# A change to a kernel

A Trainium2 kernel in raw Bass. Each change is traced through the code before it is run; then its result is given, and at the end why.

## The inputs

From the reference program:

~~~python
D_MODEL = 1024
BATCH = 1
SEQ = 512
DEPTH = 2
DEC_BATCH = 8
DEC_SEQ = 4
PAST_LEN = 1024
PAGE_SIZE = 128
N_A_LAYERS = DEPTH // 2
N_B_LAYERS = DEPTH - N_A_LAYERS
CHUNK = 128
A_WIDTH = 3 * D_MODEL // 4
A_GROUPS = 4
A_GROUP_DIM = A_WIDTH // A_GROUPS
MEM_TOKENS = 256
MEM_HEADS = 4
MEM_HEAD_DIM = 64
MEM_WIDTH = MEM_HEADS * MEM_HEAD_DIM
HEAD_DIM = 64
NSA_HEADS = A_WIDTH // HEAD_DIM
NSA_KV_HEADS = 4
GQA_GROUP = NSA_HEADS // NSA_KV_HEADS
NSA_WIDTH = NSA_HEADS * HEAD_DIM
KV_WIDTH = NSA_KV_HEADS * HEAD_DIM
N_BRANCH = 3
CMP_BLOCK = 32
CMP_STRIDE = 16
CMP_RATIO = CMP_BLOCK // CMP_STRIDE
CMP_HIDDEN = 2 * HEAD_DIM
SEL_BLOCK = 64
SEL_TOPK = 16
WINDOW = 512
SEL_Q_BLOCK = 32
ROPE_THETA = 500000.0
ROPE_DIM = HEAD_DIM // 4
D_FF = 4 * D_MODEL
DEEPNORM_ALPHA = (2.0 * DEPTH) ** 0.25
DEEPNORM_BETA = (8.0 * DEPTH) ** -0.25
LN_EPS = 1e-5
NEG = -1e30
FORCE_BONUS = 1e4
kernel_name = "yoco_gmlp_nsa_memory_decoder_step"
~~~

The reference program's inputs, by name, type and shape:

~~~text
x_prompt: float32 [1, 512, 1024]
x_sample: float32 [8, 4, 1024]
cache_cmp_kv: float32 [80, 128, 2, 4, 64]
cache_slc_kv: float32 [80, 128, 2, 4, 64]
cache_win_kv: float32 [8, 512, 2, 4, 64]
cache_mem_kv: float32 [2, 8, 256, 2, 4, 64]
page_table: int32 [8, 8]
mem_prompt: float32 [1, 256, 1024]
w_in_a: float32 [1, 1024, 1792]
ln_v_g: float32 [1, 768]
ln_v_b: float32 [1, 768]
w_spatial: float32 [1, 4, 128, 128]
b_spatial: float32 [1, 4, 128]
w_out_a: float32 [1, 1024, 1024]
w_in_b: float32 [1, 1024, 1060]
w_out_b: float32 [1, 1024, 1024]
w_kv_shared: float32 [1024, 1536]
cmp_pe: float32 [32, 2, 64]
w_phi1: float32 [32, 2, 64, 128]
w_phi2: float32 [2, 128, 64]
w_mem_kv: float32 [2, 1024, 512]
ln1_g: float32 [2, 1024]
ln1_b: float32 [2, 1024]
ln2_g: float32 [2, 1024]
ln2_b: float32 [2, 1024]
w_up: float32 [2, 1024, 4096]
w_down: float32 [2, 4096, 1024]
~~~

## The kernel

This version passes the check below. Parts that the changes do not touch are left out, as marked.

~~~python
from contextlib import ExitStack
import numpy as np
import concourse.bass as bass
from concourse import mybir
F32 = mybir.dt.float32
F32R = mybir.dt.float32r
I32 = mybir.dt.int32
ACT = mybir.ActivationFunctionType
ALU = mybir.AluOpType
AX = mybir.AxisListType.X
P = 128
D = 1024
KD = D // P
SEQ, NB, DEC = 512, 8, 4
SAMP = NB * DEC
TOK = SEQ + SAMP
HALF = TOK // 2
NQT = SEQ // P
NT = NQT + 1
AW = 768
KA = AW // P
HD = 64
NH, NG, GQ = 12, 4, 3
FF = 4096
MEM = 256
PAST, PAGE = 1024, 128
# ... lines 27 to 36 left out
C_ID, C_ONE, C_CAUS, C_CMP, C_VAL = 0, 128, 256, 768, 896
C_COS, C_SIN, C_NEW, C_WIN = 897, 937, 977, 1037
C_OV, C_SUMR, C_J, C_BD, C_REP, C_K8, C_K16, C_EPS, C_MIX = 1041, 1055, 1103, 1117, 1125, 1157, 1158, 1159, 1160
NCONST = 1160
SLOT = 2048
def shape_constants():
# ... lines 43 to 53 left out
    for j in range(NQT + 1):
        pos = (P * j + p if j < NQT else PAST + p % DEC).astype(np.float32)
# ... lines 56 to 74 left out
def weight_slots(w):
# ... lines 76 to 82 left out
    def down(m, half, tile):
        rows = m[half * FF // 2:(half + 1) * FF // 2, tile * P:(tile + 1) * P]
# ... lines 85 to 105 left out
T_OUTB = T_INB + 25
T_MLP1 = T_OUTB + 8
def build(nc, w, o, scratch):
    with ExitStack() as ctx:
        base = [(nc.sbuf_base + 31) // 32 * 32]
        def sb(name, shape, dt=F32, at=None):
            size = int(np.prod(shape[1:])) * 4
            if at is None:
                at = base[0]
                base[0] += (size + 31) // 32 * 32
            addr[name] = at
            return nc.alloc_sbuf_tensor_at(name, shape, dt, offset=at)
        addr = {}
        def sem(name):
            return ctx.enter_context(nc.semaphore(name))
        ps = ctx.enter_context(nc.psum_tensor("ps", [P, 8, 512], F32))
        cst = sb("cst", [P, NCONST])
        resid = sb("resid", [P, KD, TOK])
        XPAD = KD * TOK + 96
        x_hi = sb("x_hi", [P, XPAD], F32R)
        x_lo = sb("x_lo", [P, XPAD], F32R)
        w_raw = sb("w_raw", [P, 2, SLOT])
        w_hi = sb("w_hi", [P, 2, SLOT], F32R)
        w_lo = sb("w_lo", [P, 2, SLOT], F32R)
        arena = sb("arena", [P, 2 * 16 * TOK])
# ... lines 131 to 133 left out
        walt = sb("walt", [P, 4 * SLOT], F32, at=addr["w_hi"])
# ... lines 135 to 149 left out
        pages_s = sb("pages_s", [P, NB], I32)
        rows_s = sb("rows_s", [P, NB], I32)
        q_bd = sb("q_bd", [P, 2, NB, QROWS])
        o_s = sb("o_s", [P, KD, SAMP])
        stat = sb("stat", [P, 64])
        lnbuf = sb("lnbuf", [P, 8 * TOK], F32, at=addr["sum1"])
        assert addr["tmp"] + 2 * TOK * 4 == addr["sum1"] + 8 * TOK * 4
        q_k_hi = sb("q_k_hi", [P, 5120], F32R, at=addr["arena"])
        masks_r = sb("masks_r", [P, 512], F32R, at=addr["arena"] + 4 * 5120)
        q_t_lo = sb("q_t_lo", [P, KA, TOK], F32R, at=addr["arena"] + 4 * 10432)
        k_t_lo = sb("k_t_lo", [P, 2, 2, TOK], F32R, at=addr["arena"] + 4 * 14784)
        xc_hi = sb("xc_hi", [P, 2 * 8 * 512], F32R, at=addr["arena"])
        xc_lo = sb("xc_lo", [P, 2 * 8 * 512], F32R, at=addr["arena"] + 4 * 8192)
        phi_hi = sb("phi_hi", [P, 2 * SLOT], F32R, at=addr["resid"])
        phi_lo = sb("phi_lo", [P, 2 * SLOT], F32R, at=addr["sum1"])
        phi_raw = sb("phi_raw", [P, 2 * SLOT], F32, at=addr["w_raw"])
        small_rows = sb("small_rows", [P, 2 * NB * QROWS], F32, at=addr["q_bd"])
        q_mem = [sb(f"q_mem{i}", [P, NB * P], F32, at=addr[x] + 4 * KA * TOK) for i, x in enumerate(("x_hi", "x_lo"))]
# ... lines 168 to 174 left out
        def x3(t):
            return t[:, 0:KD * TOK].rearrange("p (k t) -> p k t", k=KD)
        ident = cst[:, C_ID:C_ID + P]
        ones = cst[:, C_ONE:C_ONE + P]
        def region(t, at, *shape, parts=P):
            n = int(np.prod(shape))
            v = t[0:parts, at:at + n]
            names = "abcd"[:len(shape)]
            if len(shape) == 1:
                return v
            return v.rearrange(f"p ({' '.join(names)}) -> p {' '.join(names)}",
                               **{x: s for x, s in zip(names[:-1], shape[:-1])})
# ... lines 187 to 229 left out
        def split_hi(act, par, loaded_at, tiles_at, n):
# ... lines 231 to 233 left out
            nc.scalar.activation(w_hi[:, par, 0:n], w_raw[:, par, 0:n], ACT.Copy).then_inc(hi_ready, 1)
# ... lines 235 to 251 left out
        def feature_tile(pe, par, bank, c0, nk, width, src_hi, src_lo, late=None):
# ... lines 253 to 269 left out
        def halves(ap):
# ... lines 271 to 314 left out
        def act_square(act, src, par, ready, ready_at, ln, step, cols=slice(0, TOK)):
# ... lines 316 to 318 left out
        def pool_sums(pool, src, par, ready, ready_at, ln, step, cols=slice(0, TOK)):
# ... lines 320 to 367 left out
        def tail_tiles(j):
            first = [T_OUTA + 4, T_MLP0 + 46, T_OUTB + 4, T_MLP1 + 46][j]
# ... lines 370 to 377 left out
        def half_tile(pe, par, bank, c0, nk, width, src_hi, src_lo, half, midway=None):
# ... lines 379 to 389 left out
        def pe_tail(pe, j):
            tiles, per = tail_tiles(j), TAIL[j] // 2
            last = [W_OUTA + 2, W_MLP0 + 30, W_OUTB + 2, W_MLP1 + 30][j]
# ... lines 393 to 486 left out
        def dve_norm(dve, j, half, between=None):
# ... lines 488 to 589 left out
        def act_mlp(act, l):
            for h in range(2):
# ... lines 592 to 595 left out
                def up(i, first, last):
                    for e in range(2):
                        if not (first and e == 0):
                            split(i, e, 0, t0 + 2 * e + 4 * i)
                        for n in range(2):
# ... lines 601 to 603 left out
                            bank = 2 * (t % 2) + (4 if first and e == 1 else 0)
# ... lines 605 to 673 left out
        def sp_mlp(sp, l):
            m_up, m_down = w["w_up"][l].rearrange("(k p) n -> p k n", p=P), w["w_down"][l]
            for h in range(2):
# ... lines 677 to 683 left out
                def down(i, first, last):
                    for e in range(2):
# ... lines 686 to 688 left out
                        rows = m_down[h * FF // 2:(h + 1) * FF // 2, bass.ds(P * e + 2 * P * i, P)]
# ... lines 690 to 703 left out
        turned = sem("turned")
# ... lines 705 to 710 left out
        blocks = sem("blocks")
# ... lines 712 to 735 left out
        def sp_stage0(sp):
            pt = w["page_table"]
# ... lines 738 to 762 left out
        def sp_pages(sp):
            pt = w["page_table"]
# ... lines 765 to 796 left out
        def turn_views(n):
            c, s = n // 8 % 2, n % 8
            for e in range(2):
                for hp in range(2):
                    src = ps[HD * hp:HD * hp + HD, 2 + n % 4, 2 * P * e:2 * P * (e + 1)]
                    hi, lo = (xc_group(t, c, s)[HD * e:HD * e + HD, :].rearrange("p (g h x) -> p g h x", g=2, h=2)[:, :, hp, :]
# ... lines 803 to 820 left out
        def pe_hidden_split(pe, q, c, between):
            if q:
                pe.wait_ge(gelued, 2 * (q - 1) + c + 1)
            for s in range(8):
                pe.wait_ge(turned_dve, 16 * q + 8 * c + s + 1)
                for j in range(2):
                    out, hi, lo = (x.rearrange("p (h y) -> p h y", h=NG) for x in
                                   (ps[:, 6 + c, :], xc_group(xc_hi, c, s), xc_group(xc_lo, c, s)))
                    out, hi, lo = out[:, :, 0:P - 2 * j], hi[:, :, 2 * j:P], lo[:, :, 2 * j:P]
# ... lines 830 to 858 left out
        def pe_compress_hidden(pe, q, src, wts, n0, n_seq, n_str):
            for c in range(2):
# ... lines 861 to 866 left out
                for s in range(8):
                    nc.tensor.matmul(out, wts[:, s, c, :], src[:, c, s, :], start=s == 0, stop=False,
                                     skip_group_check=True)
                for s in range(8):
                    nxt = src[:, c, s, :].rearrange("p (a n) -> p a n", n=n_str)[:, :, 1:n_str]
                    mm = nc.tensor.matmul(out1, wts[:, 8 + s, c, :], nxt, start=False, stop=s == 7,
                                          skip_group_check=True)
                mm.then_inc(hidden, 1)
        def act_compress_gelu(act, q, dst, cols, cs=(0, 1)):
# ... lines 876 to 954 left out
        def dve_stage0(dve):
            def phi(c):
                dve.wait_ge(phi_hi_ready, c + 1)
                lo, raw, hi = (phi_tiles(t)[:, :, c, :] for t in (phi_lo, phi_raw, phi_hi))
# ... lines 959 to 1012 left out
        mkv = region(arena, 13184, 2, 2, 512)
        def pool_stage1(pool):
            pool.wait_ge(turned, 48)
# ... lines 1016 to 1040 left out
        def act_stage1(act):
            for n in range(10, 14):
                act.wait_ge(x_turned, n + 1)
                k = 4 * (n % 2)
                nc.scalar.activation(m_hi[:, k:k + 4, (n - 10) // 2 * P:((n - 10) // 2 + 1) * P],
                                     ps[:, 4 + n % 4, :].rearrange("p (k m) -> p k m", k=4), ACT.Copy).then_inc(mem_hi_ready, 1)
            for s in range(W_MEM, W_MEM + 4):
# ... lines 1048 to 1051 left out
                if s in (W_MEM + 1, W_MEM + 2):
                    k = s - W_MEM - 1
                    nc.scalar.activation(x3(x_hi)[:, 4 * k:4 * k + 4, :], resid[:, 4 * k:4 * k + 4, :],
                                         ACT.Copy).then_inc(x_hi_ready, 1)
                for j in range(2):
                    t = 2 * s + j
                    act.wait_ge(tile_done, t + 1)
                    nc.scalar.activation(mkv[:, s // 2, j, 256 * (s % 2):256 * (s % 2) + 256],
                                         ps[:, 2 * (t % 2), 0:256], ACT.Copy).then_inc(read_act, 1)
            meet(act, 1)
        def dve_stage1(dve):
            for n in range(14):
                dve.wait_ge(x_turned, n + 1)
                k = 4 * (n % 2)
                bank = ps[:, 4 + n % 4, :]
                if n < 10:
                    m, c = (P, P * (n // 2)) if n < 8 else (SAMP, SEQ)
                    nc.vector.tensor_copy(resid[:, k:k + 4, c:c + m],
                                          bank[:, 0:4 * m].rearrange("p (k m) -> p k m", k=4)).then_inc(x_read, 1)
# ... lines 1071 to 1078 left out
            nc.vector.memset(x_lo[:, KD * TOK:XPAD].bitcast(F32), 0.0).then_inc(operands_ready, 1)
            for s in range(W_MEM, W_MEM + 5):
                if s >= 2:
                    dve_split(dve, s)
                if s in (W_MEM + 2, W_MEM + 3):
                    k = s - W_MEM - 2
                    dve.wait_ge(x_hi_ready, k + 1)
                    nc.vector.tensor_tensor(x3(x_lo)[:, 4 * k:4 * k + 4, :], resid[:, 4 * k:4 * k + 4, :],
                                            x3(x_hi)[:, 4 * k:4 * k + 4, :].bitcast(F32), ALU.subtract)
# ... lines 1088 to 1094 stand in the diff
            return {**att_sem, "past": past}
# ... lines 1096 to 1137 stand in the diff
                    if u["prepared"]:
                        pe.wait_ge(prep_ready, u["prepared"])
                    if k >= 2:
                        pe.wait_ge(*after(sm, "exp_done", 2 * k - 2))
                    for out, lhsT, rhs, first, last in u["scores"](2 + 2 * (k % 2)):
                        mm = nc.tensor.matmul(out, lhsT, rhs, start=first, stop=last, skip_group_check=True)
                    mm.then_inc(sm["scored"], 1)
                v = k - TURN_LAG
                if 0 <= v < len(duos):
                    for e in range(2):
                        pe.wait_ge(*after(sm, "normed", 2 * v + e + 1))
                        if v >= 1:
                            pe.wait_ge(*after(sm, "pt_dve" if e else "pt_act", v))
# ... lines 1151 to 1181 stand in the diff
            else:
# ... lines 1183 to 1190 stand in the diff
                    if u["block"] is not None:
                        nc.scalar.activation(att["pc"], att["pc"], ACT.Exp).then_inc(sm["exp_done"], 2)
                    else:
                        if k >= 3:
                            act.wait_ge(*after(sm, "turned", 2 * k - 4))
                        for e in range(2):
# ... lines 1197 to 1208 stand in the diff
                    done += 1
        def dve_att(dve, att, sm, before):
            def chained(ins):
# ... lines 1212 to 1218 stand in the diff
                    dve.wait_ge(*after(sm, "scored", k + 1))
                    if u["block"] is not None:
                        if u["turned"]:
                            dve.wait_ge(*after(sm, "turned", u["turned"]))
                        sc = duo_banks(k, 384).rearrange("p e (a n) -> p e a n", n=32)
# ... lines 1224 to 1231 left out
                if 0 <= v < len(duos):
                    u, r = duos[v], 2 * (v % 4)
                    dve.wait_ge(*after(sm, "exp_done", 2 * v + 2))
                    if u["block"] is not None:
                        st = att["pc_st"]
                        chained(nc.vector.tensor_reduce(st[:, 24:48], att["pc"].rearrange("p (a n) -> p a n", n=32), AX, ALU.add))
                        chained(nc.vector.reciprocal(st[:, 24:48], st[:, 24:48]))
                        nc.vector.tensor_tensor(st[:, 48:72].rearrange("p (e r i) -> p e r i", e=2, r=GQ),
                                                st[:, 24:48].rearrange("p (e r i) -> p e r i", e=2, r=GQ), u["gate"],
                                                ALU.mult).then_inc(sm["weight"], 1)
                    else:
                        nc.vector.reciprocal(stat[:, 16 + r:18 + r], stat[:, 8 + r:10 + r]).then_inc(sm["weight"], 1)
# ... lines 1244 to 1250 stand in the diff
                    nc.vector.tensor_tensor(x["lo"], src.rearrange("p (a t) -> p a t", a=x["hi"].shape[1]),
                                            x["hi"].bitcast(F32), ALU.subtract).then_inc(sm["lo"], 1)
                    done += 1
        def pool_att(pool, att, sm):
            for k, u in enumerate(att["duos"]):
                pool.wait_ge(*after(sm, "weight", k + 1))
# ... lines 1257 to 1264 left out
                        ins = nc.gpsimd.tensor_scalar(pr, pr, one, u["gate"](e), ALU.mult, ALU.mult)
                    ins.then_inc(sm["normed"], 1)
        def act_samples(act, k0):
            nc.scalar.activation(x3(x_hi)[:, k0:KD, SEQ:TOK], o_s[:, k0:KD, :], ACT.Copy).then_inc(samples_hi, 1)
# ... lines 1269 to 1281 left out
        def pool_mem_key(pool, l, M, sm, b):
            kv = w["cache_mem_kv"][l].rearrange("b (p s) c h d -> b p s (c h d)", s=2)
            n = M["k"].shape[1]
            if b >= n:
                pool.wait_ge(sm["turned"], M["past"]["turned"] + b - n + 1)
# ... lines 1287 to 1290 left out
        def pe_mem_keys(pe, M, sm, between=None):
# ... lines 1292 to 1299 left out
            for b in range(NB):
# ... lines 1301 to 1307 left out
                mm.then_inc(sm["turned"], 1)
# ... lines 1309 to 1318 left out
        def pe_mem_values(pe, M, sm):
            pe.wait_ge(sm["pt_ready"], M["past"]["pt_ready"] + 1)
            pe.wait_ge(sm[M["v_in"]], 16 * NB)
            for x in range(2 * NB):
                b, tt = x // 2, x % 2
# ... lines 1324 to 1342 left out
        def act_mem_sums(act, M, sm):
            act.wait_ge(sm["summed"], M["past"]["summed"] + 1)
            nc.scalar.activation(M["sums"][:, 0:8 * P].rearrange("p (b c) -> p b c", b=2), ps[0:8, 0:2, :],
                                 ACT.Copy).then_inc(sm["exp_done"], 1)
        def dve_mem_queries(dve, M, sm):
            dve.wait_ge(sm["q_ready"], M["past"]["q_ready"] + 1)
            for h in range(NG):
                e, tt = h % 2, h // 2
# ... lines 1351 to 1363 left out
        def dve_mem_probs(dve, M, sm):
            dve.wait_ge(sm["p_turned"], M["past"]["p_turned"] + 1)
            nc.vector.tensor_copy(M["pt"], ps[:, 6, 0:MEM].rearrange("p (s m) -> p s m", s=2)).then_inc(sm["pt_ready"], 1)
        def dve_mem_sums(dve, M, sm):
            dve.wait_ge(sm["summed"], M["past"]["summed"] + 2)
            at = M["sum_banks"][2]
            nc.vector.tensor_copy(M["sums"][:, 8 * P:16 * P].rearrange("p (b c) -> p b c", b=2),
                                  ps[0:8, at:at + 2, :]).then_inc(sm["normed"], 1)
        def dve_mem_merge(dve, M, sm):
            dve.wait_ge(sm["p_turned"], M["past"]["p_turned"] + 2)
            for h in range(NG):
                e, tt = h % 2, h // 2
# ... lines 1376 to 1396 left out
        qm_a = region(arena, 6528, 2, TOK)
# ... lines 1398 to 1402 left out
        km_a = region(arena, 16896, 2, MEM)
        mem_a, ua, samples_hi = mem_sems("mem"), att_sems({k: 0 for k in ATT_SIGNALS}), sem("samples_hi")
        MA = {"k": region(arena, 7616, NB, 2, 256), "kt": region(arena, 11712, 2, 2, MEM), "p": region(arena, 12736, 256),
              "v": [region(walt, 4096 * (b // 4) + 512 * (b % 4), 2, 256) for b in range(NB)],
              "q": [x[:, :].rearrange("p (b m) -> p b m", b=NB) for x in q_mem],
              "pt": region(arena, 7616, 2, P), "sums": region(arena, 7936, 16 * P, parts=8), "qt": qm_a,
              "key_bank": 0, "score_bank": 2, "sum_banks": (0, 1, 6, 7), "merge_bank": 1, "v_in": "v_in0", "past": {k: 0 for k in mem_a}}
        def group_parts(n):
# ... lines 1411 to 1435 stand in the diff
            pool.dma_start(ws[:, :, :], w["w_spatial"][0].rearrange("g t s -> t g s")).then_inc(ws_in, 16)
            bs = w["b_spatial"]
            pool.dma_start(bsp[:, :, :].rearrange("p g t -> p (g t)"),
                           bass.AP(bs.tensor, bs.offset, [[0, P], [1, 4 * P]])).then_inc(ws_in, 16)
            for b in range(NB):
                pool_mem_key(pool, 0, MA, mem_a, b)
            pool.wait_ge(*out_of(7))
            for l in range(2):
                pool.dma_start(o["mem_kv"][l].rearrange("(j p) x -> p j x", p=P), mkv[:, l, :, :]).then_inc(outputs, 16)
# ... lines 1445 to 1461 left out
        def pe_stage2(pe):
# ... lines 1463 to 1477 left out
            pe.wait_ge(v_normed, KA)
# ... lines 1479 to 1506 left out
            pe.wait_ge(mix_read, KA)
# ... lines 1508 to 1657 left out
        v_bank = region(arena, 6400, 5, 2, 256)
        gm = region(arena, 8960, 5, 292)
        q_t = region(arena, 10432, KA, TOK)
        qm_b = region(arena, 13696, 2, TOK)
# ... lines 1662 to 1826 left out
        def pool_stage3(pool):
            nc.gpsimd.memset(q_bd[:, :, :, :], 0.0).then_inc(q_bd_clear, 1)
            names = ("cmp", "slc", "win")
            for c in range(6):
                br, kv = c // 2, c % 2
# ... lines 1832 to 1836 left out
                done = kv_out[c] if c < 2 else outputs
                pool.dma_start(o[names[br] + "_p"].rearrange("(j p) v x -> v p j x", p=P)[kv], src[:, 0:4, :]).then_inc(done, 16)
                if br < 2:
                    dst = o[names[br] + "_s"][:, kv, :]
                    pool.dma_start(dst, src[0:SAMP, NQT, :]).then_inc(done, 16)
                else:
                    for b in range(NB):
                        pool.dma_start(o["win_s"][b, 512 - DEC:512, kv, :], src[DEC * b:DEC * b + DEC, NQT, :]).then_inc(outputs, 16)
# ... lines 1845 to 1848 left out
            pool.dma_start(scratch, gm[0:SAMP, NQT, 0:36]).then_inc(gates_out, 16)
# ... lines 1850 to 1865 left out
        mem_b, ub = mem_a, att_sems(att_totals(att_first))
# ... lines 1867 to 1871 left out
        at = 4096
# ... lines 1873 to 1879 left out
        c_turned, c_copied, c_gated, c_imp, c_imp_read, c_imp2, c_done = (
            sem(f"c_{x}") for x in ("turned", "copied", "gated", "imp", "imp_read", "imp2", "done"))
        slc_in = [sem("slc_in_0"), sem("slc_in_1"), sem("slc_in_2")]
        s_turned, s_read_a, s_read_d, s_scored, s_max, s_exp, s_normed, s_summed, s_moved, s_sum_turned, s_out = (
            sem(f"s_{x}") for x in ("turned", "read_act", "read_dve", "scored", "max", "exp", "normed",
# ... lines 1885 to 1894 left out
        P_LO = 64
# ... lines 1896 to 1898 left out
        mkv_b = region(walt, 6144, 2, 512)
        km_b = region(walt, 7168, 2, MEM)
        sums_s = region(walt, 5376, 2, 256, parts=112)
        mkv_b_in = sem("mkv_b_in")
        km_b_turned = sem("km_b_turned")
        km_b_read = sem("km_b_read")
        ptc = [region(lnbuf, 3072, 2, 3, P), region(walt, 6144, 2, 3, P)]
        q_lo, k_lo = q_t_lo, k_t_lo
        q_hi = [q_k_hi[:, 2560 * p:2560 * p + 1536].rearrange("p (r t) -> p r t", r=GQ) for p in range(2)]
        k_hi = [q_k_hi[:, 2560 * p + 1536:2560 * p + 2560].rearrange("p (b t) -> p b t", b=2) for p in range(2)]
        ident_r, caus_r, cmp_r = masks_r[:, 0:P], masks_r[:, P:2 * P], masks_r[:, 2 * P:3 * P]
        kc_hi = masks_r[:, 3 * P:3 * P + 64].rearrange("p (g n) -> p g n", g=2)
# ... lines 1911 to 1917 stand in the diff
                        yield (ps[:, bank + e, 0:384].rearrange("p (r i n) -> p r i n", i=NQT, n=32), ident_r,
                               strided(cmp_r[:, 0:1], (0, GQ), (32, NQT), (1, 32)), True, False)
                    for i in range(NQT):
                        for r in range(GQ):
                            at, q = 32 * (NQT * r + i), slice(i * P, (i + 1) * P)
                            for x, (a, b) in enumerate(((q_hi[p][:, r, q], kc_hi[:, p, :]), (q_hi[p][:, r, q], kc_lo[:, p, :]),
                                                        (q_lo[:, GQ * p + r, q], kc_hi[:, p, :]))):
                                for e in range(2):
                                    half = slice(HD * e, HD * e + HD)
                                    yield ps[:, bank + e, at:at + 32], a[half], b[half], False, x == 2
# ... lines 1928 to 1934 stand in the diff
                    q = slice(i * P, (i + 1) * P)
                    for x, (a, b) in enumerate(((q_hi[p][:, r, q], k_hi[p][:, br, 0:n]), (q_hi[p][:, r, q], k_lo[:, br, p, 0:n]),
                                                (q_lo[:, GQ * p + r, q], k_hi[p][:, br, 0:n]))):
# ... lines 1938 to 1949 stand in the diff
                    for e in range(2):
                        at = HD * (2 * p + e)
                        yield ps[HD * e:HD * e + HD, bank, 0:GQ * P], vc_p[rows, at:at + HD], ptc[p][rows, e, :, :]
                return values
# ... lines 1954 to 1960 stand in the diff
                        for r in range(GQ):
# ... lines 1962 to 1979 stand in the diff
            return [(0, k)] if k < 5 else [(1, (k - second) // 2)] if k in range(second, second + 10, 2) else []
        TILES_FIRST = [next(k for k, u in enumerate(att_second["duos"]) if u["prepared"] > PREP_SMALL + PREP_PAIR * p) for p in range(2)]
        def prep_part(p, x):
            if x < GQ:
                return q_hi[p][:, x, :], q_t[:, GQ * p + x, 0:SEQ], q_lo[:, GQ * p + x, 0:SEQ], SCALE
            return k_hi[p][:, x - GQ, :], k_t[:, x - GQ, p, 0:SEQ], k_lo[:, x - GQ, p, 0:SEQ], 1.0
        def act_prep(act, k):
            if k == 0:
                nc.scalar.activation(kc_hi, kc_p[:, :, :], ACT.Copy)
                nc.scalar.activation(ident_r, ident, ACT.Copy)
                nc.scalar.activation(caus_r, cst[:, C_CAUS + 384:C_CAUS + 512], ACT.Copy)
                nc.scalar.activation(cmp_r, cst[:, C_CMP:C_CMP + P], ACT.Copy).then_inc(prep_hi, 1)
            for p, x in prep_steps(k):
                hi, raw, _, scale = prep_part(p, x)
                nc.scalar.activation(hi, raw, ACT.Copy, scale=scale).then_inc(prep_hi, 1)
        def dve_prep(dve, k):
            if k == 0:
                dve.wait_ge(prep_hi, 1)
                nc.vector.tensor_tensor(kc_lo, kc_p[:, :, :], kc_hi.bitcast(F32), ALU.subtract).then_inc(prep_ready, 1)
            for p, x in prep_steps(k):
                hi, raw, lo, scale = prep_part(p, x)
                dve.wait_ge(prep_hi, PREP_SMALL + PREP_PAIR * p + x + 1)
                nc.vector.scalar_tensor_tensor(out=lo, in0=raw, scalar=scale, in1=hi.bitcast(F32), op0=ALU.mult,
                                               op1=ALU.subtract).then_inc(prep_ready, 1)
# ... lines 2004 to 2011 left out
        def pool_stage4(pool):
# ... lines 2013 to 2025 left out
            pool.dma_start(walt[0:32, 0:STRIDE * ROW], src).then_inc(cmp_p_in, 16)
            load_phi1(pool, phi1_b, phi1_b_in)
            slc_load(0)
            pool.wait_ge(mem_b["turned"], MB["past"]["turned"] + NB)
            win_load(0)
            pool.wait_ge(turned, 80)
            pool.dma_start(mkv_b[:, :, :], o["mem_kv"][1].rearrange("(j p) x -> p j x", p=P)).then_inc(mkv_b_in, 16)
            pool.wait_ge(blocks, 5)
# ... lines 2034 to 2042 left out
        def pe_stage4(pe):
# ... lines 2044 to 2053 left out
                    mm = nc.tensor.transpose(ps[0:NCS, 6, QROWS * b:QROWS * b + QROWS], small["pc"][:, b, 0:NCS],
                                             ident[0:QROWS, 0:QROWS])
# ... lines 2056 to 2138 left out
            def values(b):
# ... lines 2140 to 2144 left out
                chunks = [(hi[:, x, :], lo[:, x, :]) for hi, lo, n in ((s_hi, s_lo, 8), (w_hi_, w_lo_, 4)) for x in range(n)]
                for c, parts in enumerate(chunks):
                    for x, v in enumerate(parts):
                        nc.tensor.matmul(ps[0:112, 7, at:at + 256], pt_s[:, c, :], v, start=c == 0 and x == 0, stop=False,
                                         skip_group_check=True)
# ... lines 2150 to 2184 left out
        def probs_copy(eng, who, b, x, bank):
            chunks, n = (slice(0, 8), 8) if x == 6 else (slice(8, 12), 4)
            hi, lo = pt_s[:, chunks, 0:QROWS], pt_s[:, chunks, P_LO:P_LO + QROWS]
# ... lines 2188 to 2192 left out
            if x == 6:
                eng.wait_ge(s_read_a, s_group(b, 6) // 2 + 1)
                nc.vector.tensor_tensor(lo, src, hi.bitcast(F32), ALU.subtract).then_inc(s_pt_lo, 1)
            else:
                eng.wait_ge(s_pt_hi, b + 1)
                nc.vector.tensor_copy(pt_n[:, :, :], bank[0:SAMP, 4 * QROWS:6 * QROWS].rearrange("p (s m) -> p s m", m=QROWS))
                nc.vector.tensor_tensor(lo, src, hi.bitcast(F32), ALU.subtract).then_inc(s_read_d, 1)
        def s_copy(eng, who, b, xs):
            for x in xs:
# ... lines 2202 to 2207 left out
                bank = ps[:, 4 + n % 3, :]
# ... lines 2209 to 2218 left out
        def act_stage4(act):
            def compressed():
                act.wait_ge(c_centred, 1)
                nc.scalar.activation(small["pc"][:, :, 0:NCS], small["pc"][:, :, 0:NCS], ACT.Exp, scale=SCALE).then_inc(c_exp, 1)
# ... lines 2223 to 2230 left out
            def move_sums(b):
# ... lines 2232 to 2234 left out
                nc.scalar.activation(sums_s[:, b % 2, :], ps[0:112, 7, 256 * (b % 2):256 * (b % 2) + 256],
                                     ACT.Copy).then_inc(s_moved, 1)
            def v_high(b):
# ... lines 2238 to 2240 left out
                for raw, hi, _ in (win_v(b), slc_v(b)):
                    nc.scalar.activation(hi, raw, ACT.Copy).then_inc(s_v_hi, 1)
# ... lines 2243 to 2256 left out
                    move_sums(b - 1)
                act.wait_ge(s_scored, 2 * b + 2)
                s_copy(act, "act", b + 1, range(6))
                s_copy(act, "act", b, range(6, 8))
                v_high(b + 1)
# ... lines 2262 to 2268 stand in the diff
        def bcast(ap, n):
            return strided(ap[:, 0:1], (ap.ap[1][0], NB), (0, n))
        def dve_stage4(dve):
            def chained(ins):
                c = dve_chain(ins)
                dve.wait_ge(dve_step, c)
            st, pc, mx, imp, eq = (small[k] for k in ("st", "pc", "mx", "imp", "eq"))
# ... lines 2276 to 2319 left out
            dve.wait_ge(blocks, 5)
# ... lines 2321 to 2380 left out
            first = strided(gm[:, 0, 0:1], (3, NH))
# ... lines 2382 to 2418 left out
        block = ctx.enter_context(nc.Block())
# ... lines 2420 to 2516 left out
~~~

## The check

Each version is built for the chip and then run in the instruction-level simulator with its race detector on. The run must end, and the outputs must be finite and agree with the reference within bounds. A version can fail by a data race, a semaphore race, a deadlock, NaN or inf, wrong values, a read of memory that it has not written, or a refusal by the build. The simulator fills memory that was never written with NaN and refuses most reads of bytes that still belong to an earlier tile.

## Change 1, to the kernel above

~~~diff
--- before.py
+++ after.py
@@ -1088,7 +1088,7 @@
             meet(dve, 1)
         def strided(start, *dims):
             return bass.AP(start.tensor, start.offset, [list(start.ap[0])] + [list(d) for d in dims])
-        TURN_LAG, PIECE_LAG = 2, 1
+        TURN_LAG, VALUE_LAG, PT_PLACES = 3, 4, 3
         ATT_SIGNALS = ("scored", "max_ready", "exp_done", "weight", "normed", "turned", "pt_act", "pt_dve", "summed", "hi", "lo")
         att_sem = {k: sem(f"att_{k}") for k in ATT_SIGNALS}
         def att_sems(past):
@@ -1096,42 +1096,19 @@
         def after(sm, k, n):
             return sm[k], sm["past"][k] + n
         def att_totals(att):
-            n, units, outs = len(att["duos"]), len(att["units"]), len(att["outs"])
+            n, outs = len(att["duos"]), len(att["outs"])
             return {"scored": n, "max_ready": n, "exp_done": 2 * n, "weight": n, "normed": 2 * n, "turned": 2 * n,
-                    "pt_act": n, "pt_dve": n, "summed": units, "hi": outs, "lo": outs}
-        def att_pieces(duos, units):
-            pieces, pending, k, done = [], [], 0, 0
-            while done < len(units) or pending:
-                while done < len(units) and units[done]["last_duo"] <= k - TURN_LAG - PIECE_LAG:
-                    pending.append([done, 0])
-                    done += 1
-                here = []
-                while pending:
-                    n, c = pending[0]
-                    chunks = units[n]["chunks"]
-                    take = chunks - c if len(pending) > 1 else min(chunks - c, -(-chunks // 3))
-                    here.append((n, c, c + take))
-                    if c + take == chunks:
-                        pending.pop(0)
-                        units[n]["done_at"] = k
-                    else:
-                        pending[0][1] = c + take
-                    if len(pending) <= 1:
-                        break
-                pieces.append(here)
-                k += 1
-            return pieces
-        def pt_place(att, unit, e):
-            u, pitch = att["units"][unit], att["pitch"]
-            at = pitch * (2 * (unit % 2) + e)
-            return att["pt"][:, at:at + u["chunks"] * u["cols"]].rearrange("p (c x) -> p c x", x=u["cols"])
+                    "pt_act": n, "pt_dve": n, "summed": sum(u["block"] is None for u in att["duos"]), "hi": outs, "lo": outs}
+        def pt_place(att, u, e):
+            at = 1024 * (u["nth"] % PT_PLACES) + 512 * e
+            return att["pt"][:, at:at + u["n"]].rearrange("p (c x) -> p c x", x=P)
         def duo_banks(k, n):
             return ps[:, 2 + 2 * (k % 2):4 + 2 * (k % 2), 0:n]
         def no_prep(eng, k):
             return
         def pe_att(pe, att, sm, before=no_prep):
-            duos, units, pieces = att["duos"], att["units"], att["pieces"]
-            for k in range(max(len(duos) + TURN_LAG, len(pieces))):
+            duos = att["duos"]
+            for k in range(len(duos) + VALUE_LAG):
                 before(pe, k)
                 if k < len(duos):
                     u = duos[k]
@@ -1151,31 +1128,31 @@
                         for c in range(0, duos[v]["n"], P):
                             mm = nc.tensor.transpose(ps[:, 6 + e, c:c + P], att["p"](duos[v], v, e)[:, c:c + P], ident)
                         mm.then_inc(sm["turned"], 1)
-                for n, c0, c1 in pieces[k] if k < len(pieces) else ():
-                    u = units[n]
-                    if c0 == 0:
-                        pe.wait_ge(*after(sm, "pt_act", u["last_duo"] + 1))
-                        pe.wait_ge(*after(sm, "pt_dve", u["last_duo"] + 1))
-                        if u["first"] and u["out"] >= 2:
+                v = k - VALUE_LAG
+                if 0 <= v < len(duos) and duos[v]["block"] is None:
+                    u = duos[v]
+                    pe.wait_ge(*after(sm, "pt_act", v + 1))
+                    pe.wait_ge(*after(sm, "pt_dve", v + 1))
+                    if u["first"]:
+                        if u["out"] >= 2:
                             pe.wait_ge(*after(sm, "lo", u["out"] - 1))
-                        if u["block"] is not None:
-                            for out, lhsT, rhs in u["block"](u["out"] % 2):
-                                nc.tensor.matmul(out, lhsT, rhs, start=True, stop=False, skip_group_check=True)
-                    for c in range(c0, c1):
+                        for out, lhsT, rhs in u["blocks"](u["out"] % 2):
+                            nc.tensor.matmul(out, lhsT, rhs, start=True, stop=False, skip_group_check=True)
+                    cols = slice(u["pos"] * P, (u["pos"] + 1) * P)
+                    chunks = u["n"] // P
+                    for c in range(chunks):
                         for e in range(2):
-                            mm = nc.tensor.matmul(ps[HD * e:HD * e + HD, u["out"] % 2, 0:u["cols"]], u["v"](c, e),
-                                                  pt_place(att, n, e)[:, c, :],
-                                                  start=u["first"] and u["block"] is None and c == 0,
-                                                  stop=u["last"] and c == u["chunks"] - 1, skip_group_check=True)
-                    if c1 == u["chunks"]:
-                        mm.then_inc(sm["summed"], 1)
+                            mm = nc.tensor.matmul(ps[HD * e:HD * e + HD, u["out"] % 2, cols], u["v"](c, e), pt_place(att, u, e)[:, c, :],
+                                                  start=u["opens"] and c == 0, stop=u["last"] and c == chunks - 1,
+                                                  skip_group_check=True)
+                    mm.then_inc(sm["summed"], 1)
         def att_copy(eng, e, att, sm, v):
             u = att["duos"][v]
             eng.wait_ge(*after(sm, "turned", 2 * v + e + 1))
             if u["free_at"]:
                 eng.wait_ge(*after(sm, "summed", u["free_at"]))
             dst = att["ptc"][u["block"]][:, e, :, :] if u["block"] is not None else \
-                pt_place(att, u["unit"], e)[:, :, u["pos"] * P:(u["pos"] + 1) * P]
+                pt_place(att, u, e)
             src = ps[:, 6 + e, 0:u["n"]].rearrange("p (c x) -> p c x", x=P)
             if e == 0:
                 nc.scalar.activation(dst, src, ACT.Copy).then_inc(sm["pt_act"], 1)
@@ -1183,8 +1160,11 @@
                 nc.vector.tensor_copy(dst, src).then_inc(sm["pt_dve"], 1)
         def act_att(act, att, sm, before):
             duos, outs, done = att["duos"], att["outs"], 0
-            for k in range(len(att["pieces"]) + 2):
+            for k in range(len(duos) + VALUE_LAG + 1):
                 before(act, k)
+                v = k - TURN_LAG
+                if 0 <= v < len(duos):
+                    att_copy(act, 0, att, sm, v)
                 if k < len(duos):
                     u, r = duos[k], 2 * (k % 4)
                     act.wait_ge(*after(sm, "max_ready", k + 1))
@@ -1197,12 +1177,9 @@
                             nc.scalar.activation(att["p"](u, k, e), ps[:, 2 + 2 * (k % 2) + e, 0:u["n"]], ACT.Exp,
                                                  bias=stat[:, r + e:r + e + 1],
                                                  accum_out=stat[:, 8 + r + e:9 + r + e]).then_inc(sm["exp_done"], 1)
-                v = k - TURN_LAG
-                if 0 <= v < len(duos):
-                    att_copy(act, 0, att, sm, v)
-                while done < len(outs) and att["units"][outs[done]["unit"]]["done_at"] < k:
+                while done < len(outs) and outs[done]["duo"] < k - VALUE_LAG:
                     x = outs[done]
-                    act.wait_ge(*after(sm, "summed", x["unit"] + 1))
+                    act.wait_ge(*after(sm, "summed", duos[x["duo"]]["nth"] + 1))
                     src = ps[:, done % 2, 0:x["cols"]]
                     nc.scalar.activation(x["hi"], src.rearrange("p (a t) -> p a t", a=x["hi"].shape[1]),
                                          ACT.Copy).then_inc(sm["hi"], 1)
@@ -1212,7 +1189,7 @@
                 c = dve_chain(ins)
                 dve.wait_ge(dve_step, c)
             duos, outs, done = att["duos"], att["outs"], 0
-            for k in range(len(att["pieces"]) + 3):
+            for k in range(len(duos) + VALUE_LAG + 2):
                 before(dve, k)
                 if k < len(duos):
                     u, r = duos[k], 2 * (k % 4)
@@ -1244,7 +1221,7 @@
                 v = k - TURN_LAG
                 if 0 <= v < len(duos):
                     att_copy(dve, 1, att, sm, v)
-                while done < len(outs) and att["units"][outs[done]["unit"]]["done_at"] < k - 1:
+                while done < len(outs) and outs[done]["duo"] < k - VALUE_LAG - 1:
                     x = outs[done]
                     dve.wait_ge(*after(sm, "hi", done + 1))
                     src = ps[:, done % 2, 0:x["cols"]]
@@ -1411,25 +1388,23 @@
             g = 2 * (n // 3)
             return [[(g, slice(0, P))], [(g, slice(0, HD)), (g + 1, slice(HD, P))], [(g + 1, slice(0, P))]][n % 3]
         def mem_att(qt, kt, rows):
-            duos, units, outs = [], [], []
+            duos, outs = [], []
             for tt in range(2):
                 for i in range(NQT):
                     def scores(bank, tt=tt, i=i):
                         for e in range(2):
                             half = slice(HD * e, HD * e + HD)
                             yield ps[:, bank + e, 0:MEM], qt[half, tt, i * P:(i + 1) * P], kt[half, tt, :], True, True
-                    duos.append({"block": None, "prepared": 0, "scores": scores, "n": MEM, "gate": None, "unit": tt, "pos": i,
-                                 "free_at": 0})
-                units.append({"last_duo": len(duos) - 1, "chunks": MEM // P, "cols": SEQ, "out": tt, "first": True, "last": True,
-                              "block": None, "v": lambda c, e, tt=tt: rows[:, c, 256 + P * tt + HD * e:256 + P * tt + HD * e + HD]})
-                outs.append({"unit": tt, "cols": SEQ, "hi": x3(x_hi)[:, KA + tt:KA + tt + 1, 0:SEQ],
+                    duos.append({"block": None, "prepared": 0, "scores": scores, "n": MEM, "gate": None, "nth": len(duos), "pos": i,
+                                 "free_at": max(len(duos) - PT_PLACES + 1, 0), "out": tt, "first": i == 0, "opens": i == 0, "last": i == NQT - 1, "blocks": lambda bank: (),
+                                 "v": lambda c, e, tt=tt: rows[:, c, 256 + P * tt + HD * e:256 + P * tt + HD * e + HD]})
+                outs.append({"duo": len(duos) - 1, "cols": SEQ, "hi": x3(x_hi)[:, KA + tt:KA + tt + 1, 0:SEQ],
                              "lo": x3(x_lo)[:, KA + tt:KA + tt + 1, 0:SEQ]})
-            return duos, units, outs
+            return duos, outs
         def att_a():
-            duos, units, outs = mem_att(qm_a, km_a, mkv[:, 0, :, :])
+            duos, outs = mem_att(qm_a, km_a, mkv[:, 0, :, :])
             p_a = region(arena, 4608, 3, 2, MEM)
-            return {"duos": duos, "units": units, "outs": outs, "pieces": att_pieces(duos, units), "pitch": 2 * SEQ,
-                    "p": lambda u, k, e: p_a[:, k % 3, e, :], "pt": region(lnbuf, 0, 4 * 2 * SEQ)}
+            return {"duos": duos, "outs": outs, "p": lambda u, k, e: p_a[:, k % 3, e, :], "pt": region(lnbuf, 0, PT_PLACES * 1024)}
         prep_hi, prep_ready = sem("prep_hi"), sem("prep_ready")
         att_first = att_a()
         def pool_stage2(pool):
@@ -1911,7 +1886,7 @@
         kc_lo = masks_r[:, 3 * P + 64:4 * P].rearrange("p (g n) -> p g n", g=2)
         TILES = (3, 2, 1, 0)
         PREP_SMALL, PREP_PAIR = 1, 5
-        def nsa_att(duos, units, outs):
+        def nsa_att(duos, outs):
             def block_duo(p):
                 def scores(bank):
                     for e in range(2):
@@ -1928,7 +1903,7 @@
                 older = [k for k, u in enumerate(duos) if u["block"] is not None]
                 duos.append({"block": p, "prepared": PREP_SMALL + PREP_PAIR * (p + 1), "scores": scores, "n": 384,
                              "gate": strided(gm[:, 0, 18 * p:18 * p + 1], (9, 2), (3, GQ), (292, NQT)),
-                             "free_at": 2 if p else 0, "turned": 2 * older[0] + 2 if older else 0})
+                             "free_at": 2 * NQT if p else 0, "turned": 2 * older[0] + 2 if older else 0})
             def tile_duo(p, i, br, r):
                 n = P * (i + 1)
                 def scores(bank):
@@ -1938,12 +1913,15 @@
                         for e in range(2):
                             half = slice(HD * e, HD * e + HD)
                             yield ps[:, bank + e, 0:n], a[half], b[half], x == 0, False
-                    for e in range(2):
-                        yield ps[:, bank + e, n - P:n], ident_r, caus_r, False, True
+                    for e, c in ((0, 0), (1, HD), (1, 0), (0, HD)):
+                        rows = slice(c, c + HD)
+                        yield ps[:, bank + e, n - P + c:n], ident_r[rows, :], caus_r[rows, c:P], False, (e, c) in ((1, 0), (0, HD))
                 hd = GQ * 2 * p + r
                 duos.append({"block": None, "prepared": PREP_SMALL + PREP_PAIR * (p + 1), "scores": scores, "n": n,
                              "gate": lambda e: gm[:, i, 3 * (hd + GQ * e) + 1 + br:3 * (hd + GQ * e) + 2 + br],
-                             "unit": len(units), "pos": r, "free_at": max(len(units) - 1, 0)})
+                             "pos": r, "out": len(outs), "first": br == 0 and r == 0, "opens": False, "last": br == 1,
+                             "blocks": block_values(p, i),
+                             "v": lambda c, e: v_bank[:, c, br, HD * (2 * p + e):HD * (2 * p + e) + HD]})
             def block_values(p, i):
                 def values(bank):
                     rows = slice(32 * i, 32 * i + 32)
@@ -1954,7 +1932,7 @@
             last_mem = duos.pop()
             block_duo(0)
             duos.append(last_mem)
-            units[-1]["last_duo"] += 1
+            outs[-1]["duo"] += 1
             for p in range(2):
                 for i in TILES:
                     for br in range(2):
@@ -1962,18 +1940,17 @@
                             if p == 0 and i == TILES[-1] and br == 1 and r == GQ - 1:
                                 block_duo(1)
                             tile_duo(p, i, br, r)
-                        units.append({"last_duo": len(duos) - 1, "chunks": i + 1, "cols": GQ * P, "out": len(outs),
-                                      "first": br == 0, "last": br == 1, "block": block_values(p, i) if br == 0 else None,
-                                      "v": lambda c, e, p=p, br=br: v_bank[:, c, br, HD * (2 * p + e):HD * (2 * p + e) + HD]})
                     rows, cols = slice(GQ * p, GQ * p + GQ), slice(i * P, (i + 1) * P)
-                    outs.append({"unit": len(units) - 1, "cols": GQ * P, "hi": x3(x_hi)[:, rows, cols], "lo": x3(x_lo)[:, rows, cols]})
-            return duos, units, outs
+                    outs.append({"duo": len(duos) - 1, "cols": GQ * P, "hi": x3(x_hi)[:, rows, cols], "lo": x3(x_lo)[:, rows, cols]})
+            for n, u in enumerate(x for x in duos if x["block"] is None):
+                u["nth"], u["free_at"] = n, max(n - PT_PLACES + 1, 0)
+            return duos, outs
         def att_b():
-            duos, units, outs = nsa_att(*mem_att(qm_b, km_b, mkv_b))
+            duos, outs = nsa_att(*mem_att(qm_b, km_b, mkv_b))
             p_b, pc = region(lnbuf, 0, 3, 2, 512), region(arena, 5632, 768)
-            return {"duos": duos, "units": units, "outs": outs, "pieces": att_pieces(duos, units), "pitch": GQ * 512,
+            return {"duos": duos, "outs": outs,
                     "p": lambda u, k, e: pc[:, 384 * e:384 * e + 384] if u["block"] is not None else p_b[:, k % 3, e, 0:u["n"]],
-                    "pt": region(walt, 0, 4 * GQ * 512), "pc": pc, "pc_st": region(arena, 17320, 72), "ptc": ptc}
+                    "pt": region(walt, 0, PT_PLACES * 1024), "pc": pc, "pc_st": region(arena, 17320, 72), "ptc": ptc}
         att_second = att_b()
         def prep_steps(k):
             second = TILES_FIRST[1] - 12
@@ -2262,7 +2239,7 @@
             move_sums(NB - 1)
             meet(act, 4)
             act_att(act, att_second, ub, act_prep)
-            act.wait_ge(*after(ub, "summed", len(att_second["units"])))
+            act.wait_ge(*after(ub, "summed", att_totals(att_second)["summed"]))
             act_split(act, W_OUTB)
             act_samples(act, 0)
             meet(act, 5)
~~~

### Trace

1. Hunks in order.
   - Constants: `TURN_LAG` 2→3, `PIECE_LAG` removed, `VALUE_LAG`=4 and `PT_PLACES`=3 added.
   - `att_totals`: `summed` counts non-block duos. `att_pieces` is gone. `pt_place` gives 1024 words per duo, 512 per e.
   - `pe_att`: value matmuls run per duo into bank `out % 2`, columns `pos*P`.
   - `att_copy`: destination is the new place.
   - `act_att`: the copy moves before the exp, with new loop length and output test. `dve_att`: a new loop length and output test too.
   - `mem_att`, `att_a`: per-duo fields, and `pt` becomes 3072 words of `lnbuf`.
   - `nsa_att`: block `free_at` 2→8; the causal mask becomes four K=64 matmuls; tile fields, `outs[-1]["duo"]`, and `nth`/`free_at` are assigned at the end.
   - `att_b`: `pt` is walt 0..3072. `act_stage4`: the final `summed` count.

2. Indices. `mem_att` gives duos 0..7, nth 0..7, outs duo 3 and 7. `last_mem = duos.pop()`, then `block_duo(0)` takes index 7 and the last memory duo takes 8; `outs[-1]["duo"] += 1` gives 8. Tiles start at index 9 with nth 8, and `"out": len(outs)` is 2 there because outs are appended after the br/r loops. Non-block duos number 8 + 2·4·2·3 = 56. `att_first` yields 8, and `att_totals(att_first)` feeds `ub`'s past, so the bases agree.

3. Probability slots. Exp k writes `p_b[k % 3]`, last read by the transposes of duo k-3. The wait `after(sm, "turned", 2 * k - 4)` equals 2(k-3)+2, both halves of that duo. For k=3 it is 2. Lag 3 is exactly covered.

4. Transposed places. nth 3 uses place 0, last used by nth 0; `free_at = max(n - 3 + 1, 0)` = 1, so summed ≥ 1. nth 55: 53, meaning nth 52 is summed, and 55%3 = 52%3 = 1. Size: 1024·2+512+512 = 3072, inside the region. The longest tile n=512 fills its half exactly.

5. Could the new lags deadlock? Take ACT step k=10: it copies duo 7, needing turned 15. PE step 10 first scores duo 10 after exp_done 18, which is duo 8, exp'd in ACT step 8. PE turns duo 7 after normed (weight of duo 7, whose exp came at ACT step 7) and pt_act ≥ 7, copied at ACT step 9. Nothing needs ACT step 10's exp. The copy of duo 12 (nth 11) at ACT step 15 needs summed 9, values of nth 8 = duo 9, at PE step 13, which needs pt_act 10 from ACT step 12. All of these lie earlier. The left-out line sets the DVE weight lag, but the printed wait `exp_done, 2 * v + 2` permits lag 1.

6. Tails. The last duo L-1 has values at PE step L+3, the last of `range(L+4)`. ACT emits the output when duo < k-4, at k = L+4, last of `range(L+5)`. DVE emits at k = L+5, last of `range(L+6)`. The ACT wait `duos[x["duo"]]["nth"] + 1` gives 4 for memory out 0, and 8 for out 1 (duo 8, nth 7). For out 2 (duo 14, nth 13) it is 14. Each is right.

7. Output banks. Out 2 uses bank 0 and waits lo ≥ 1; out 3 waits lo ≥ 2 at PE step 19, while DVE writes that lo at step 14. There is no cycle. The wait is on the first duo only, and the rest follow on PE.

8. Written bits. Memory i=0, c=0 has start=True for e=0 (partitions 0–63) and e=1 (64–127). The Trainium skill's PSUM page says such a start clears the bank over the quadrants written. Columns 128.. for i=1 then find clear bits and overwrite; c=1 adds. With tiles, `blocks` starts columns 0..384 for both halves and every tile matmul adds. i is not restarted midway, because `opens` is False. Correct sums result.

9. `ptc` readiness and reuse. Block values of out 2 run at duo 9, after `pt_act` ≥ 10, which includes duo 7. For p=1, the block duo precedes the last p=0 tile, so it is copied before the first p=1 tile. ptc[1] lies over `mkv_b` (walt 6144); `free_at` 2*NQT = 8 means all eight memory duos are summed. The closures `"v"` and `block_values(p, i)` bind the arguments of `tile_duo`; `block_values` is defined before the first call.

10. Stat columns, modulo 4. The reciprocal for duo v overwrites the one of v-4, which Pool read. At lag 1, DVE step v+1 follows the copy of duo v-3 in step v, whose turned wait implies normed of v-3 and so of v-4. Ordered.

11. Mask values. c=0 adds `caus_r` rows 0–63 over all 128 columns. c=64 adds rows 64–127 over columns 64–127. Omitted: query ≥ 64, key < 64, which the causal diagonal tile allows, hence zero (the constants' construction is left out, but its use fixes query on partitions). Stop falls on (1,0) and (0,64), the last for each bank. Stationary [64,128] and moving [64,128-c] share start partitions, and both are F32R.

12. Do these matmuls conflict in PSUM? Sequence: row tile 0 into bank e0, row tile 64 into bank e1, row tile 0 into bank e1, row tile 64 into bank e0. The PSUM page warns that different row tiles must not write one bank at the same time. The second (64 columns) and third both hit bank e1 from different row tiles. The third needs row tile 0, busy for 128 columns with the first, while the second streams only 64; the fourth follows the third. So the order chosen tends to separate them in time, yet no semaphore does. All are on one queue, and matmuls start and complete in program order. Whether the simulator's detector flags row tiles of one engine is not shown. This remains the one open hazard.

13. Copy before exp on ACT: neighbours touch bank 6 against 2–5 and different SBUF places. The exp's own waits are intact. Left-out uses of `units` or `pieces` cannot be judged.

14. Weighing: lags, counts, slots and bits close. The riskiest access is the probability slot rewritten at lag 3, closed by the `turned` wait at `2 * k - 4`. The row-tile sequence of step 12 is a possible bank conflict, not a certain one. The forecast is that the version should pass, with a data race as the main alternative.

Verdict before the run: it passes the check (chance of passing: 70 in 100).

### Result

The version failed with a data race.

~~~text
PsumBankConflict: PSUM bank conflict (core 0): PE WRITE(ps) and the earlier PE WRITE(ps) both use PSUM bank 5, partitions 0-31, and nothing orders them: the earlier instruction is PE instruction #7757 and engine PE is only synchronized with PE instructions through #7735. PSUM collision: two Tensor Engine matmuls from different row tiles (stationary operands at SBUF partitions 64 and 0, tiling mode 64x128) write the same PSUM bank quadrant (partitions 0-127 and 0-127) without ordering. The PE array runs different row tiles of one tiling mode concurrently; on trn2 this is NRT error 1004 (PSUM_COLLISION) at 4 or more fp32 columns per matmul and silently wrong sums at 1-2 columns.
Prior Instruction I-8468 :  PE Matmult out=[dt.float32@ps_set+3008:[[4096, 128], [1, 64]]] in=[dt.float32r@masks_r_83_set+32960:[[512, 64], [1, 64]], dt.float32r@masks_r_83_set+32768:[[512, 64], [1, 128]]] start_tensor_calc=False stop_tensor_calc=False tile_size=(64, 128) tile_position=(64, 0) 
Current Instruction I-8469 :  PE Matmult out=[dt.float32@ps_set+2944:[[4096, 128], [1, 128]]] in=[dt.float32r@masks_r_83_set+128:[[512, 64], [1, 128]], dt.float32r@masks_r_83_set:[[512, 64], [1, 128]]] start_tensor_calc=False stop_tensor_calc=True tile_size=(64, 128) tile_position=(0, 0) 
~~~

## Trying a fix

Step 12 left this hazard open: I-8468 is its second matmul (row tile 64, columns 64), I-8469 its third (row tile 0), both into bank 5, unordered. The fourth repeats the slip in bank 4. Full-height K=128 masks remove the paired row tiles without a wait.

~~~diff
--- before.py
+++ after.py
@@ -1914,7 +1914,6 @@
                             half = slice(HD * e, HD * e + HD)
                             yield ps[:, bank + e, 0:n], a[half], b[half], x == 0, False
-                    for e, c in ((0, 0), (1, HD), (1, 0), (0, HD)):
-                        rows = slice(c, c + HD)
-                        yield ps[:, bank + e, n - P + c:n], ident_r[rows, :], caus_r[rows, c:P], False, (e, c) in ((1, 0), (0, HD))
+                    for e in range(2):
+                        yield ps[:, bank + e, n - P:n], ident_r, caus_r, False, True
                 hd = GQ * 2 * p + r
                 duos.append({"block": None, "prepared": PREP_SMALL + PREP_PAIR * (p + 1), "scores": scores, "n": n,
~~~

Each bank then receives scores from only one 64-row tile and a full-height mask, the sequence that the passing kernel had, with the same sums and one stop per bank. No semaphore or space total changes. The new lags, three places and per-duo sums stay. A fault later in the second attention could have been hidden by this stop, but the traced waits close there, so a pass is likely. Chance of passing: 87 in 100.

The patched version passed the check.

The run confirms that full-height masks remove the reported conflict and that the lags, places and per-duo sums pass beside them; it was not run on a chip. The patch cures the fault: no bank's scores now mix 64-row tiles. It gives up the split mask, and with it the omitted quarter of each diagonal tile, while the rest of the change stays. No run tested the fourth matmul's pair alone. The forecast's claim that the traced waits close rests in part on a weight lag of 1 on the Vector engine, which steps 5 and 10 assume and which stands in left-out lines.

## Why change 1 failed

The deciding rule is the Trainium skill's PSUM page on row tiles: software must keep different row tiles of one tiling mode from writing one bank at the same time. Queue order does not do so.

Before the change `ident_r` and `caus_r` entered whole, so each mask matmul took all 128 rows of the array. The score matmuls before it used one row tile per bank.

A chip would be exposed too: the page measured error 1004 at 4 or more fp32 columns, and the split masks exceed that.

The trace in hindsight. Step 12 found the exact pair and then discounted it. It argued that "the order chosen tends to separate them in time", and called it open "whether the simulator's detector flags row tiles of one engine". Stream lengths are no ordering. In-order start and completion does not keep two matmuls apart either, since the array runs different row tiles concurrently, as the message says. `rows` following `c` while the bank follows `e` showed this before the run.

Step 12 also listed the first and the fourth matmul in bank e0 from row tiles 0 and 64, but did not name them as a second pair; that "the fourth follows the third" in the queue does not order it after the first.

Step 11 was right on start partitions and stop flags; steps 3, 4 and 6 hold on recounting. Step 14 ranked the fault as merely possible, though it sits in every tile duo's scores, and named as riskiest the probability slot that step 3 had closed.

To carry over. When matmuls take only part of the array's rows, as the K=64 halves here do, write down for each the operand's start partition and the output's bank and quadrants. Two row tiles of one tiling mode that write one bank on the same quadrant are a fault if only queue order or stream lengths keep them apart.
